# A change to a kernel

A Trainium2 kernel in raw Bass. Each change is traced through the code before it is run; then its result is given, and at the end why.

## The inputs

From the reference program:

~~~python
D_MODEL = 1024
BATCH = 1
SEQ = 256
DEPTH = 1
HEAD_DIM = 64
D_MIX = D_MODEL
MOBA_HEADS = 8
MOBA_BLOCK = 256
MOBA_TOPK = 3
DIFF_HEADS = 4
DIFF_V_DIM = 2 * HEAD_DIM
Q_BLOCK = 128
MOBA_W = MOBA_HEADS * HEAD_DIM
DIFF_QK_W = DIFF_HEADS * 2 * HEAD_DIM
DIFF_V_W = DIFF_HEADS * DIFF_V_DIM
PROJ_COLS = 3 * MOBA_W + 2 * DIFF_QK_W + DIFF_V_W
SPLITS = (MOBA_W, 2 * MOBA_W, 3 * MOBA_W, 3 * MOBA_W + DIFF_QK_W, 3 * MOBA_W + 2 * DIFF_QK_W)
PEER_HEADS = 8
PEER_N_KEYS = 128
PEER_N_EXPERTS = PEER_N_KEYS * PEER_N_KEYS
PEER_D_QUERY = 256
PEER_D_HALF = PEER_D_QUERY // 2
PEER_TOPK = 16
PEER_CHUNK = 128
RMS_EPS = 1e-6
kernel_name = 'hybrid_moba_diffattn_peer_layer'
_drawn_inputs = setup_inputs
def setup_inputs(seed: int = 0) -> dict:
    key = jax.random.key(seed)
    ks = jax.random.split(key, 13)
    f32 = jnp.float32
    def nrm(k, shape, scale):
        return jax.random.normal(k, shape, f32) * scale
    def gain(k, shape):
        return 1.0 + 0.02 * jax.random.normal(k, shape, f32)
    return {
        'x': nrm(ks[0], (BATCH, SEQ, D_MODEL), 1.0),
        'norm1_g': gain(ks[1], (DEPTH, D_MODEL)),
        'w_in': nrm(ks[2], (DEPTH, D_MODEL, PROJ_COLS), D_MODEL ** -0.5),
        'moba_qk_norm_g': gain(ks[3], (DEPTH, 2, HEAD_DIM)),
        'diff_qk_norm_g': gain(ks[4], (DEPTH, 2, HEAD_DIM)),
        'diff_lambda': nrm(ks[5], (DEPTH, 4, HEAD_DIM), 0.1),
        'diff_subln_g': gain(ks[6], (DEPTH, DIFF_V_DIM)),
        'w_out': nrm(ks[7], (DEPTH, D_MIX, D_MODEL), D_MIX ** -0.5),
        'norm2_g': gain(ks[8], (DEPTH, D_MODEL)),
        'peer_w_query': nrm(ks[9], (DEPTH, D_MODEL, PEER_HEADS * PEER_D_QUERY), D_MODEL ** -0.5),
        'peer_sub_keys': nrm(ks[10], (DEPTH, PEER_HEADS, 2, PEER_N_KEYS, PEER_D_HALF), PEER_D_HALF ** -0.5),
        'peer_u': nrm(ks[11], (DEPTH, PEER_N_EXPERTS, D_MODEL), D_MODEL ** -0.5),
        'peer_v': nrm(ks[12], (DEPTH, PEER_N_EXPERTS, D_MODEL), 0.3),
    }
def setup_inputs(seed=0):
    import zlib
    import numpy as np
    out = dict(_drawn_inputs(seed))
    spreads = {}
    factors = {'moba_qk_norm_g': 5.768, 'diff_qk_norm_g': 3.136, 'diff_subln_g': 3.366, 'norm2_g': 3.195}
    for name, (base, spread) in spreads.items():
        noise = np.random.default_rng([zlib.crc32(name.encode()), seed]).standard_normal(out[name].shape)
        drawn = base * np.exp(spread * noise) if base else spread * noise
        out[name] = __import__('jax').numpy.asarray(drawn.astype(out[name].dtype))
    for name, factor in factors.items():
        out[name] = (out[name] * factor).astype(out[name].dtype)
    return out
~~~

## The kernel

This version passes the check below. Parts that the changes do not touch are left out, as marked.

~~~python
import math
from contextlib import ExitStack
import concourse.bass as bass
from concourse import mybir
F32 = mybir.dt.float32
F32R = mybir.dt.float32r
U32 = mybir.dt.uint32
BF16 = mybir.dt.bfloat16
ALU = mybir.AluOpType
ACT = mybir.ActivationFunctionType
AX = mybir.AxisListType
P = 128
SEQ = 256
D = 1024
HALVES = SEQ // P
KD = D // P
HEAD = 64
MOBA_HEADS = 8
DIFF_HEADS = 4
COLS = 512
TOPK = 16
PEER_HEADS = 8
N_KEYS = 128
SLOTS = PEER_HEADS * TOPK
HP = PEER_HEADS * 2
TILES = N_KEYS
EPS = 1e-6
LAM_INIT = 0.8 - 0.6 * math.exp(-0.3 * 0)
MASKED = -1.0e30
REMOVED = -3.0e38
W_LOADS = 4
W_PARTS = 3
CHUNK = 4 * COLS
PROJ_CHUNKS = 12
W_CHUNKS = PROJ_CHUNKS + 4 + 8
TAIL_TILES = 4
GATE_TILES = 16
LAG = TAIL_TILES + GATE_TILES
assert LAG % 4 == 0 and TILES % 4 == 0
CAND_ROWS = 17
BLOCK_ORDER = [3, 4, 5, 0, 1, 2]
QK_TURN = {0: 0, 1: 1, 3: 2, 4: 3}
QK_TENSOR = [2, 3, 0, 1]
INSTANCES = MOBA_HEADS + 2 * DIFF_HEADS
MIXES = MOBA_HEADS + DIFF_HEADS
TOK_STEP = 8
GROUP = 2
G1, G2, GQK, GSUB = 0, 8, 16, 20
N_GAINS = 21
def layer(nc, x, norm1_g, w_in, moba_g, diff_g, diff_lambda, subln_g, w_out, norm2_g, w_query, sub_keys,
          peer_u, peer_v, out):
    keep = ExitStack()
    base = (nc.sbuf_base + 31) // 32 * 32
    class Region:
        def __init__(self, at):
            self.at = at
        def put(self, name, shape, dt=F32):
            t = nc.alloc_sbuf_tensor_at(name, shape, dt, offset=self.at)
            size = 2 if dt == BF16 else 4
            for n in shape[1:]:
                size *= n
            self.at += (size + 31) // 32 * 32
            return t
    whole = Region(base)
    ident = whole.put("ident", [P, P])
    gains = whole.put("gains", [P, N_GAINS])
    routes = whole.put("routes", [P, 5, SEQ], BF16)
    xn_hi = whole.put("xn_hi", [P, KD, SEQ], F32R)
    xn_lo = whole.put("xn_lo", [P, KD, SEQ], F32R)
    stream_at = whole.at
    u_raw = whole.put("u_raw", [P, 2, D])
    v_raw = whole.put("v_raw", [P, 2, D])
    ut_hi_at = whole.at
    ut_hi = whole.put("ut_hi", [P, 2, KD, P], F32R)
    ut_lo = whole.put("ut_lo", [P, 2, KD, P], F32R)
    h_out = whole.put("h_out", [P, 2, SEQ])
    h_in = whole.put("h_in", [P, 2, SEQ])
    split_at = whole.at
    act_hi = whole.put("act_hi", [P, 2, SEQ], F32R)
    act_lo = whole.put("act_lo", [P, 2, SEQ], F32R)
    v_hi = whole.put("v_hi", [P, 2, D], F32R)
    v_lo = whole.put("v_lo", [P, 2, D], F32R)
    whole.at += 2048
    arena_at = whole.at
    gate_m = whole.put("gate_m", [P, SEQ, N_KEYS])
    over = Region(split_at)
    hot = over.put("hot", [P, 2, 2, N_KEYS, TOK_STEP], BF16)
    gated1 = over.put("gated1", [P, 2, 3, N_KEYS, TOK_STEP], BF16)
    key_no = over.put("key_no", [P, N_KEYS, TOK_STEP], BF16)
    assert over.at <= arena_at
    over = Region(ut_hi_at)
    ut_plain = over.put("ut_plain", [P, 2, KD, P])
    over = Region(split_at)
    qT = over.put("qT", [P, 2, SEQ])
    over = Region(arena_at)
    w_raw = over.put("w_raw", [P, W_LOADS, CHUNK])
    w_hi = over.put("w_hi", [P, W_PARTS, 4, COLS], F32R)
    under_feat = Region(over.at)
    qk_raw = under_feat.put("qk_raw", [P, HALVES, COLS])
    squares = under_feat.put("squares", [P, 2, COLS])
    featT = over.put("featT", [P, KD, SEQ])
    skT = over.put("skT", [P, HP, N_KEYS])
    routing_at = over.at
    bias_t = over.put("bias_t", [P, MOBA_HEADS, 3 * P])
    v_sb = over.put("v_sb", [P, 2, HALVES, COLS])
    x_sb = over.put("x_sb", [P, HALVES, D])
# ... lines 107 to 114 left out
    for name, n in (("ssq", 2), ("ms", 2), ("sd", 2), ("rstd", 2), ("dots", 2), ("edots", 2), ("lam", 2),
                    ("qk_ss", 64), ("qk_ms", 64), ("qk_sd", 64), ("qk_rs", 64), ("nmax", 32), ("sums", 32),
                    ("rsum", 32), ("rlam", 8), ("d_ss", 8), ("d_ms", 8), ("d_sd", 8), ("d_rs", 8),
                    ("ssq2", 4), ("ms2", 2), ("sd2", 2), ("rstd2", 2), ("ssq2s", 2), ("unused", 2)):
        tiny[name] = over.put("t_" + name, [P, n])
    assert over.at <= arena_at + 4 * SEQ * N_KEYS
    over = Region(stream_at)
    qkT = over.put("qkT", [P, 4, 4, SEQ])
    normed = over.put("normed", [P, 2, COLS])
    expd = over.put("expd", [P, 4, 3 * P])
    mixed = over.put("mixed", [P, 2, 3 * P])
    w_lo = over.put("w_lo", [P, W_PARTS, 4, COLS], F32R)
    assert over.at <= arena_at
    over = Region(routing_at)
    scores = over.put("scores", [P, HALVES, HP, N_KEYS])
    key_val = over.put("key_val", [P, HALVES, HP, TOPK])
    key_idx = over.put("key_idx", [P, HALVES, HP, TOPK], U32)
    cand = over.put("cand", [P, 2, HALVES, CAND_ROWS * 8])
    best = over.put("best", [P, HALVES, PEER_HEADS, TOPK])
    pos = over.put("pos", [P, HALVES, PEER_HEADS, TOPK], U32)
    key_idb = over.put("key_idb", [P, 2, 2, TOPK, HALVES, GROUP], BF16)
    pos_u = over.put("pos_u", [P, 2, TOPK, HALVES, GROUP], U32)
    pos_b = over.put("pos_b", [P, 3, TOPK, HALVES, GROUP], BF16)
    match = over.put("match", [P, 2, 2, TOPK, HALVES * GROUP * TOPK], BF16)
    iota16 = over.put("iota16", [P, TOPK, HALVES * GROUP * TOPK], BF16)
# ... lines 140 to 144 left out
    with keep:
        h_spill = nc.dram_tensor("h_spill", (TILES, P, SEQ), F32, kind="Internal").ap()
        ps = [keep.enter_context(nc.psum_tensor(f"bank{i}", [P, COLS], F32)) for i in range(8)]
        def sem(name):
            return keep.enter_context(nc.semaphore(name))
# ... lines 150 to 152 left out
        sk_loaded = sem("sk_loaded")
        w_loaded = [sem(f"w_loaded{i}") for i in range(W_LOADS)]
        u_loaded = [sem(f"u_loaded{i}") for i in range(2)]
        v_loaded = [sem(f"v_loaded{i}") for i in range(2)]
# ... lines 157 to 172 left out
        feat_ready = [sem("feat_ready_even"), sem("feat_ready_odd")]
        w_hi_done = sem("w_hi_done")
        w_lo_done = sem("w_lo_done")
        proj_done = sem("proj_done")
        w_used = sem("w_used")
# ... lines 178 to 207 left out
        x2_done = sem("x2_done")
# ... lines 209 to 212 left out
        xn_lo_done = sem("xn_lo_done")
        query_done = sem("query_done")
        query_ready = sem("query_ready")
        scores_done = sem("scores_done")
# ... lines 217 to 242 left out
        def need(eng, s, value):
            if not isinstance(value, int) or value > 0:
                eng.wait_ge(s, value)
        def w_source(j):
            if j >= PROJ_CHUNKS + 4:
                c = j - PROJ_CHUNKS - 4
                return w_query[0, :, c * 256:(c + 1) * 256].rearrange("(k p) n -> p k n", p=P)
            w, kh = divmod(j, 2)
            m, c = (w_in, BLOCK_ORDER[w]) if w < 6 else (w_out, w - 6)
            if w >= 6:
                kh = 1 - kh
            return m[0, kh * COLS:(kh + 1) * COLS, c * COLS:(c + 1) * COLS].rearrange("(k p) n -> p k n", p=P)
        def instance(n):
            if n < MOBA_HEADS:
                return 0, 1, n // 2, HEAD * (n % 2), n
            i, j = divmod(n - MOBA_HEADS, 2)
            return 2, 3, i, HEAD * j, 2 * i + 1
        def normalise(eng, q):
            eng.tensor_tensor(normed[:, q % 2, :].rearrange("p (h d) -> p h d", d=HEAD),
                              qk_raw[:, q % 2, :].rearrange("p (h d) -> p h d", d=HEAD),
                              tiny["qk_rs"][:, 8 * q:8 * q + 8].unsqueeze(2).to_broadcast([P, 8, HEAD]), ALU.mult)\
               .then_inc(normed_ready, 1)
# ... lines 265 to 279 left out
        def group_bank(w, h):
            return h + 2 if w == 0 else h
        def tail_bank(s):
            return 2 if s == TAIL_TILES - 1 else 2 + s % 2
        first_v = TILES - LAG
        def v_slot(q):
            if q < 2:
                return v_raw[:, q, :], v_hi[:, q, :], v_lo[:, q, :]
            return (u_raw[:, q - 2, :], ut_hi[:, q - 2, :, :].rearrange("p k n -> p (k n)"),
                    ut_lo[:, q - 2, :, :].rearrange("p k n -> p (k n)"))
        def v_arrival(q, e4):
            if q < 2:
                return v_loaded[q], e4 * 16 + (first_v // 2 * 16 + 16)
            return vx_loaded[q - 2], e4 * 16 + 16
        block = keep.enter_context(nc.Block())
        @block.sync
        def _(sp):
            for h in range(HALVES):
                sp.dma_start(x_sb[:, h, :], x[0, h * P:(h + 1) * P, :]).then_inc(x_loaded[h], 16)
            for j in range(W_CHUNKS):
                if j >= W_LOADS:
                    sp.wait_ge(w_lo_done if j - W_LOADS < PROJ_CHUNKS + 4 else w_used, j - W_LOADS + 1)
                n = 4 if j < PROJ_CHUNKS + 4 else KD
                sp.dma_start(w_raw[:, j % W_LOADS, :].rearrange("p (k n) -> p k n", k=n), w_source(j))\
                  .then_inc(w_loaded[j % W_LOADS], 16)
                if j == 0:
                    rows = [(G1, KD, norm1_g[0].rearrange("(r c) -> r c", c=P)), (G2, KD, norm2_g[0].rearrange("(r c) -> r c", c=P)),
# ... lines 307 to 316 left out
            def load_u(t, p, held=True):
                if held:
                    sp.wait_ge(ut_done, 2 * t - 2)
                sp.dma_start(u_raw[:, p, :], peer_u[0, bass.ds(t * P, P), :]).then_inc(u_loaded[p], 16)
            def load_v(t, p, held=True):
                if held:
                    sp.wait_ge(v_lo_done, t - 1)
                sp.dma_start(v_raw[:, p, :], peer_v[0, bass.ds(t * P, P), :]).then_inc(v_loaded[p], 16)
            def store_h(t, p):
                sp.wait_ge(gelu_done, t + 1)
                sp.dma_start(h_spill[bass.ds(t, 1), :, :].rearrange("a p c -> (a p) c"), h_out[:, p, :])\
                  .then_inc(h_stored[p], 16)
            def load_h(t, p, held=True):
                if held:
                    sp.wait_ge(act_lo_done, t - 1)
                sp.wait_ge(h_stored[p], (t - p) * 8 + 16)
                sp.dma_start(h_in[:, p, :], h_spill[bass.ds(t, 1), :, :].rearrange("a p c -> (a p) c"))\
                  .then_inc(h_loaded[p], 16)
            sp.wait_ge(w_used, PROJ_CHUNKS + 4)
            load_u(0, 0, False)
            load_u(1, 1, False)
# ... lines 338 to 410 left out
            def link(ins):
                links[0] += 1
                ins.then_inc(pool_link, 1)
                pool.wait_ge(pool_link, links[0])
# ... lines 415 to 417 left out
                resolve(pool, link, q)
                pool.sem_inc(resolved, 1)
        @block.scalar
        def _(act):
            act.wait_ge(ident_ready, 1)
            act.activation(tiny["unused"][:, :], ident[:, 0:2], ACT.Sqrt)
            for h in range(HALVES):
                act.wait_ge(x_loaded[h], 16)
                act.activation(scaled[:, h, :], x_sb[:, h, :], ACT.Square, accum_out=tiny["ssq"][:, h:h + 1])\
                   .then_inc(ssq_done, 1)
            def w_upper(j):
                act.wait_ge(w_loaded[j % W_LOADS], 16 * (j // W_LOADS + 1))
                need(act, w_used, j - W_PARTS + 1)
                act.activation(w_hi[:, j % W_PARTS, :, :].rearrange("p k n -> p (k n)"), w_raw[:, j % W_LOADS, :], ACT.Copy)\
                   .then_inc(w_hi_done, 1)
            act.wait_ge(ms_ready, 1)
            act.activation(tiny["sd"][:, :], tiny["ms"][:, :], ACT.Sqrt).then_inc(sd_ready, 1)
            def feat_upper(at, pair, bank, gain):
                act.wait_ge(feat_done, at)
                for i in range(2):
                    k = 2 * pair + i
                    ins = act.activation(xn_hi[:, k, :], ps[bank][:, i * SEQ:(i + 1) * SEQ], ACT.Copy,
                                         scale=gain(k))
                ins.then_inc(xn_hi_done, 1)
            w_upper(0)
            act.wait_ge(gainsT_done, 1)
            act.activation(gains[:, :], ps[0][:, 0:N_GAINS], ACT.Copy).then_inc(gains_ready, 1)
# ... lines 445 to 450 left out
            for pair in range(4):
                feat_upper(pair + 1, pair, 4 + pair, lambda k: gains[:, G1 + k:G1 + k + 1])
            w_upper(1)
            def group_copies(w):
                for h in range(HALVES):
                    if h == 0:
                        act.wait_ge(proj_done, w + 1)
                    else:
                        act.wait_ge(w_used, 2 * w + 2)
                    if w in QK_TURN:
                        need(act, normed_ready, 2 * QK_TURN[w] + h - 1)
                        to = qk_raw[:, h, :]
                    else:
                        to = v_sb[:, 1 - w // 3, h, :]
                    act.activation(to, ps[group_bank(w, h)][:, :], ACT.Copy).then_inc(copied, 1)
            def qkT_evac(q, bank):
                b, h = QK_TENSOR[q // 2], q % 2
                act.wait_ge(qkT_done, q + 1)
                act.activation(qkT[:, b, :, h * P:(h + 1) * P], ps[bank][:, :].rearrange("p (b t) -> p b t", b=4),
                               ACT.Copy, scale=gains[:, GQK + b:GQK + b + 1]).then_inc(qkT_ready, 1)
            def skT_evac(j, bank):
                act.wait_ge(skT_done, j + 1)
                act.activation(skT[:, 4 * j:4 * j + 4, :], ps[bank][:, :].rearrange("p (a n) -> p a n", a=4), ACT.Copy)\
                   .then_inc(skT_ready, 1)
            def exponentials(n, slot, row):
                for h, lo, hi in ((0, 0, P), (1, P, 3 * P)):
                    c = h * INSTANCES + n
                    ins = act.activation(expd[:, slot, lo:hi], logits[:, row, lo:hi], ACT.Exp,
                                         bias=tiny["nmax"][:, c:c + 1], accum_out=tiny["sums"][:, c:c + 1])
                return ins
            def d_exps(i):
                for j in range(2):
                    act.wait_ge(d_nmax_ready, 2 * i + j + 1)
                    need(act, mixed_ready, i - 1)
                    exponentials(MOBA_HEADS + 2 * i + j, 2 * (i % 2) + j, j).then_inc(d_exp_done, 1)
            def d_probs_evac(i):
                act.wait_ge(d_probsT_done, i + 1)
                need(act, d_heads_done, i - 1)
                act.activation(probsT[:, i % 2, :], ps[5][:, 0:3 * P], ACT.Copy).then_inc(d_probsT_ready, 1)
            for j in range(PROJ_CHUNKS):
# ... lines 491 to 517 left out
                if turn is not None:
                    cols = slice(16 * turn, 16 * turn + 16)
                    act.wait_ge(qk_ms_ready, turn + 1)
                    act.activation(tiny["qk_sd"][:, cols], tiny["qk_ms"][:, cols], ACT.Sqrt).then_inc(qk_sd_ready, 1)
                if j == PROJ_CHUNKS - 1:
                    act.wait_ge(d_ms_ready, 1)
# ... lines 524 to 537 left out
            def mix_upper(at, pair):
                act.wait_ge(feat_done, at)
                act.activation(xn_hi[:, 2 * pair:2 * pair + 2, :].rearrange("p k t -> p (k t)"), ps[pair][:, :], ACT.Copy,
                               scale=1.0 if pair < 2 else gains[:, GSUB:GSUB + 1]).then_inc(xn_hi_done, 1)
            mix_upper(5, 2)
            mix_upper(6, 3)
            def exps(n):
                act.wait_ge(nmax_ready, n + 1)
                need(act, probsT_done, n - 3)
                exponentials(n, n % 4, n % 2).then_inc(exp_done, 1)
            def probs_evac(m):
                act.wait_ge(probsT_done, m + 1)
                need(act, heads_done, m - 1)
                act.activation(probsT[:, m % 2, :], ps[2 + m % 2][:, 0:3 * P], ACT.Copy).then_inc(probsT_ready, 1)
            exps(0)
            for m in range(MOBA_HEADS):
# ... lines 554 to 556 left out
                if m == 1:
                    w_upper(14)
            for pair in (0, 1):
                mix_upper(6 + pair + 1, pair)
            w_upper(15)
            act.activation(tiny["unused"][:, :], tiny["sd"][:, :], ACT.Sqrt)
            for h in range(HALVES):
                for c in range(2):
                    act.wait_ge(x2_done, 2 * h + c + 1)
                    act.activation(scaled[:, h, c * COLS:(c + 1) * COLS], ps[4 + 2 * h + c][:, :], ACT.Square,
                                   accum_out=tiny["ssq2"][:, 2 * h + c:2 * h + c + 1]).then_inc(ssq_done, 1)
                act.wait_ge(ms_ready, h + 2)
                act.activation(tiny["sd2"][:, h:h + 1], tiny["ms2"][:, h:h + 1], ACT.Sqrt).then_inc(sd_ready, 1)
            act.wait_ge(rstd2_ready, 2)
            act.activation(scaled[:, 1, COLS:D], ps[7][:, :], ACT.Copy, scale=tiny["rstd2"][:, 1:2]).then_inc(x2_scaled, 1)
            for pair in (0, 2):
                act.wait_ge(feat_done, 8 + pair + 1)
                for k in (2 * pair, 2 * pair + 1):
                    ins = act.activation(featT[:, k, :], ps[(pair + 2) % 4][:, (k % 2) * SEQ:(k % 2 + 1) * SEQ], ACT.Copy,
                                         scale=gains[:, G2 + k:G2 + k + 1])
                ins.then_inc(feat_ready[0], 1)
            for pair in range(4):
                act.wait_ge(feat_ready[pair % 2], pair // 2 + 1)
                act.activation(xn_hi[:, 2 * pair:2 * pair + 2, :], featT[:, 2 * pair:2 * pair + 2, :], ACT.Copy)\
                   .then_inc(xn_hi_done, 1)
            def scores_evac(hp):
                act.wait_ge(scores_done, hp + 1)
                act.activation(scores[:, :, hp, :], ps[hp % 2][:, 0:SEQ].rearrange("p (h n) -> p h n", h=2), ACT.Copy)\
                   .then_inc(scores_ready, 1)
            for hp in range(HP):
                act.wait_ge(query_done, hp + 1)
                if hp >= 2:
                    act.wait_ge(scores_done, hp - 1)
                act.activation(qT[:, hp % 2, :], ps[2 + hp % 2][:, 0:SEQ], ACT.Copy).then_inc(query_ready, 1)
                if hp == 0:
                    scores_evac(0)
                elif hp > 1:
                    scores_evac(hp - 1)
            scores_evac(HP - 1)
            def ut_split_half(t, p, b):
                need(act, ut_done, 2 * t + (b + 1))
                if b == 0:
                    need(act, h_done, t - 1)
                act.activation(ut_hi[:, p, 4 * b:4 * b + 4, :].rearrange("p a b -> p (a b)"), ps[b][:, :], ACT.Copy)\
                   .then_inc(ut_hi_done, 1)
            def ut_split(t, p):
                ut_split_half(t, p, 0)
                ut_split_half(t, p, 1)
            def gelu(t, p, bank):
                need(act, h_done, t + 1)
                need(act, h_stored[p], (t - p) * 8)
                act.activation(h_out[:, p, :], ps[bank][:, 0:SEQ], ACT.Gelu).then_inc(gelu_done, 1)
            def v_split(t, p):
                need(act, act_done, t + 1)
                need(act, v_used, t - 1)
                act.activation(act_hi[:, p, :], h_in[:, p, :], ACT.Copy).then_inc(act_hi_done, 1)
                need(act, v_loaded[p], (t - p) * 8 + 16)
                act.activation(v_hi[:, p, :], v_raw[:, p, :], ACT.Copy).then_inc(v_hi_done, 1)
            def ut_copy(t, p):
                for b in range(2):
                    need(act, ut_done, 2 * t + (b + 1))
                    if b == 0:
                        need(act, h_done, t - 1)
                    act.activation(ut_plain[:, p, 4 * b:4 * b + 4, :].rearrange("p a b -> p (a b)"), ps[b][:, :], ACT.Copy)\
                       .then_inc(ut_hi_done, 1)
            ut_copy(0, 0)
            for s in range(TAIL_TILES):
                t = s + 1
                if t < TAIL_TILES:
                    ut_copy(t, t % 2)
                else:
                    ut_split(t, t % 2)
                gelu(s, s % 2, tail_bank(s))
# ... lines 630 to 632 left out
            def gate_evac(i, n):
                act.wait_ge(gate_done, 4 * i + (n + 1))
                act.activation(gate_m[:, bass.ds(i * 16 + 4 * n, 4), :].rearrange("p a b -> p (a b)"), ps[3][:, :],
                               ACT.Copy).then_inc(gate_ready, 1)
            def gate_step(i, p, first):
                s = i + TAIL_TILES
                ut_split_half(s + 1, 1 - p, 0)
                if not first:
                    gate_evac(i - 1, 2)
                ut_split_half(s + 1, 1 - p, 1)
                if not first:
                    gate_evac(i - 1, 3)
                gate_evac(i, 0)
                gelu(s, p, 2)
                gate_evac(i, 1)
# ... lines 648 to 672 left out
            def last_v_split(q, e4):
                t = e4 * 4 + (first_v + q)
                raw, hi, _ = v_slot(q)
                act.wait_ge(*v_arrival(q, e4))
                if isinstance(e4, int):
                    act.wait_ge(v_used, t - 1)
                else:
                    act.wait_ge(v_used, t - 3)
                act.activation(hi, raw, ACT.Copy).then_inc(v_hi_done, 1)
                act.wait_ge(act_done, t + 1)
                act.wait_ge(v_used, t - 1)
                act.activation(act_hi[:, q % 2, :], h_in[:, q % 2, :], ACT.Copy).then_inc(act_hi_done, 1)
# ... lines 685 to 698 left out
        def _(dve):
            steps = [0]
            def mark(ins):
                steps[0] += 1
                ins.then_inc(dve_step, 1)
                return steps[0]
            def link(ins):
                dve.wait_ge(dve_step, mark(ins))
            dve.wait_ge(ssq_done, 2)
            dve.tensor_scalar(tiny["ms"][:, :], tiny["ssq"][:, :], 1.0 / D, EPS, ALU.mult, ALU.add).then_inc(ms_ready, 1)
            dve.wait_ge(sd_ready, 1)
            link(dve.reciprocal(tiny["rstd"][:, :], tiny["sd"][:, :]))
            for h in range(HALVES):
                dve.tensor_scalar(scaled[:, h, :], x_sb[:, h, :], tiny["rstd"][:, h:h + 1], None, ALU.mult)\
                   .then_inc(scaled_ready, 1)
            def w_rest(j):
                dve.wait_ge(w_hi_done, j + 1)
                dve.tensor_tensor(w_lo[:, j % W_PARTS, :, :].rearrange("p k n -> p (k n)"), w_raw[:, j % W_LOADS, :],
                                  w_hi[:, j % W_PARTS, :, :].rearrange("p k n -> p (k n)").bitcast(F32), ALU.subtract)\
                   .then_inc(w_lo_done, 1)
            def feat_rest(at, pair, bank, gain):
                dve.wait_ge(xn_hi_done, at)
                for i in range(2):
                    k = 2 * pair + i
                    src, hi = ps[bank][:, i * SEQ:(i + 1) * SEQ], xn_hi[:, k, :].bitcast(F32)
                    ins = dve.scalar_tensor_tensor(xn_lo[:, k, :], src, gain(k), hi, ALU.mult, ALU.subtract)
                ins.then_inc(xn_lo_done, 1)
            w_rest(0)
            for pair in range(4):
                feat_rest(pair + 1, pair, 4 + pair, lambda k: gains[:, G1 + k:G1 + k + 1])
            w_rest(1)
            dve.wait_ge(lam_loaded, 16)
            for i in range(2):
# ... lines 732 to 735 left out
            def bias_and_max(n, bank, row):
                table = instance(n)[4]
                link(dve.tensor_tensor(logits[:, row, :], ps[bank][:, 0:3 * P], bias_t[:, table, :], ALU.add))
                for h, lo, hi in ((0, 0, P), (1, P, 3 * P)):
                    c = h * INSTANCES + n
                    ins = dve.tensor_reduce(tiny["nmax"][:, c:c + 1], logits[:, row, lo:hi], AX.X, ALU.max, negate=True)
                return ins
            def d_bias_and_max(i):
                for j in range(2):
                    dve.wait_ge(d_logits_done, 2 * i + j + 1)
                    need(dve, d_exp_done, 2 * (i - 1) + j + 1)
                    bias_and_max(MOBA_HEADS + 2 * i + j, 2 + j, j).then_inc(d_nmax_ready, 1)
# ... lines 748 to 816 left out
            def mix_rest(at, pair):
                dve.wait_ge(xn_hi_done, at)
                lo = xn_lo[:, 2 * pair:2 * pair + 2, :].rearrange("p k t -> p (k t)")
                hi = xn_hi[:, 2 * pair:2 * pair + 2, :].rearrange("p k t -> p (k t)").bitcast(F32)
                if pair < 2:
                    ins = dve.tensor_tensor(lo, ps[pair][:, :], hi, ALU.subtract)
                else:
                    ins = dve.scalar_tensor_tensor(lo, ps[pair][:, :], gains[:, GSUB:GSUB + 1], hi, ALU.mult, ALU.subtract)
                ins.then_inc(xn_lo_done, 1)
            for n in range(MOBA_HEADS):
                dve.wait_ge(logits_done, n + 1)
# ... lines 828 to 832 left out
                if n == 3:
                    w_rest(14)
            dve.wait_ge(exp_done, MOBA_HEADS)
            for h in range(HALVES):
# ... lines 837 to 846 left out
            for pair in (0, 1):
                mix_rest(6 + pair + 1, pair)
            w_rest(15)
            for h in range(HALVES):
                dve.wait_ge(ssq_done, 2 + 2 * h + 2)
                link(dve.tensor_tensor(tiny["ssq2s"][:, h:h + 1], tiny["ssq2"][:, 2 * h:2 * h + 1],
                                       tiny["ssq2"][:, 2 * h + 1:2 * h + 2], ALU.add))
                dve.tensor_scalar(tiny["ms2"][:, h:h + 1], tiny["ssq2s"][:, h:h + 1], 1.0 / D, EPS, ALU.mult, ALU.add)\
                   .then_inc(ms_ready, 1)
                dve.wait_ge(sd_ready, h + 2)
                dve.reciprocal(tiny["rstd2"][:, h:h + 1], tiny["sd2"][:, h:h + 1]).then_inc(rstd2_ready, 1)
                dve.wait_ge(rstd2_ready, h + 1)
                for c in range(2 - h):
                    dve.tensor_scalar(scaled[:, h, c * COLS:(c + 1) * COLS], ps[4 + 2 * h + c][:, :],
                                      tiny["rstd2"][:, h:h + 1], None, ALU.mult).then_inc(x2_scaled, 1)
            for pair in (1, 3):
                dve.wait_ge(feat_done, 8 + pair + 1)
                for k in (2 * pair, 2 * pair + 1):
                    ins = dve.tensor_scalar(featT[:, k, :], ps[(pair + 2) % 4][:, (k % 2) * SEQ:(k % 2 + 1) * SEQ],
                                            gains[:, G2 + k:G2 + k + 1], None, ALU.mult)
                ins.then_inc(feat_ready[1], 1)
            for pair in range(4):
                dve.wait_ge(xn_hi_done, 8 + pair + 1)
                dve.tensor_tensor(xn_lo[:, 2 * pair:2 * pair + 2, :], featT[:, 2 * pair:2 * pair + 2, :],
                                  xn_hi[:, 2 * pair:2 * pair + 2, :].bitcast(F32), ALU.subtract).then_inc(xn_lo_done, 1)
            def top_keys(hp):
                dve.wait_ge(scores_ready, hp + 1)
                at = [0, 0]
                for r in range(2):
                    val = [key_val[:, h, hp, 8 * r:8 * r + 8] for h in range(HALVES)]
                    for h in range(HALVES):
                        if r:
                            dve.wait_ge(dve_step, at[h])
                        at[h] = mark(dve.max(val[h], scores[:, h, hp, :]))
                    for h in range(HALVES):
                        dve.wait_ge(dve_step, at[h])
                        last = mark(dve.max_index(key_idx[:, h, hp, 8 * r:8 * r + 8], val[h], scores[:, h, hp, :]))
                        if r == 0:
                            at[h] = mark(dve.match_replace(scores[:, h, hp, :], val[h], scores[:, h, hp, :], REMOVED))
                return at[1], last
            def top_candidates(i, values_at):
                dve.wait_ge(dve_step, values_at)
                v1, v2 = key_val[:, :, 2 * i, :], key_val[:, :, 2 * i + 1, :]
                mark(dve.tensor_tensor(cand[:, i % 2, :, 0:TOPK], v1[:, :, 0:1].to_broadcast([P, HALVES, TOPK]), v2, ALU.add))
                grid = [P, HALVES, TOPK - 1, 8]
                link(dve.tensor_tensor(cand[:, i % 2, :, TOPK:].rearrange("p h (a b) -> p h a b", b=8),
                                       v1[:, :, 1:].unsqueeze(3).to_broadcast(grid),
                                       v2[:, :, 0:8].unsqueeze(2).to_broadcast(grid), ALU.add))
                at = [0, 0]
                for r in range(2):
                    top = slice(8 * r, 8 * r + 8)
                    for h in range(HALVES):
                        if r:
                            dve.wait_ge(dve_step, at[h])
                        at[h] = mark(dve.max(best[:, h, i, top], cand[:, i % 2, h, :]))
                    for h in range(HALVES):
                        dve.wait_ge(dve_step, at[h])
                        last = mark(dve.max_index(pos[:, h, i, top], best[:, h, i, top], cand[:, i % 2, h, :]))
                        if r == 0:
                            at[h] = mark(dve.match_replace(cand[:, i % 2, h, :], best[:, h, i, top], cand[:, i % 2, h, :],
                                                           REMOVED))
                return last
            def places(q):
                heads = slice(GROUP * q, GROUP * q + GROUP)
                need(dve, resolved, q - 1)
                for a in range(2):
# ... lines 913 to 922 left out
                link(dve.tensor_scalar(add, row, 1.0, 8.0, ALU.is_equal, ALU.mult))
                link(dve.tensor_tensor(b_of, place, add, ALU.add))
                slots = HALVES * GROUP * TOPK
                dve.tensor_tensor(match[:, q % 2, :, :, :],
                                  pos_b[:, 0:2, :, :, :].rearrange("p a s h g -> p a (s h g)").unsqueeze(2)
                                  .to_broadcast([P, 2, TOPK, slots]),
                                  iota16[:, :, :].unsqueeze(1).to_broadcast([P, 2, TOPK, slots]), ALU.is_equal)\
                   .then_inc(places_ready, 1)
                dve.wait_ge(places_ready, q + 1)
            dve.wait_ge(iota_ready, 2)
            for hp in range(HP):
                values_at, last = top_keys(hp)
                if hp % 2:
                    last = top_candidates(hp // 2, values_at)
                if hp % (2 * GROUP) == 2 * GROUP - 1:
                    dve.wait_ge(dve_step, last)
                    places(hp // (2 * GROUP))
            wide = [P, HALVES, PEER_HEADS, TOPK]
            dve.tensor_tensor(gexp[:, :, :, :], best[:, :, :, :], best[:, :, :, 0:1].to_broadcast(wide), ALU.subtract)\
               .then_inc(gexp_in, 1)
            resolve(dve, link, PEER_HEADS // GROUP - 1)
            dve.wait_ge(gexp_done, 1)
            link(dve.tensor_reduce(gsum[:, 0, :, :], gexp[:, :, :, :], AX.X, ALU.add))
            link(dve.reciprocal(gsum[:, 1, :, :], gsum[:, 0, :, :]))
            for h in range(HALVES):
# ... lines 948 to 950 left out
            def ut_rest_half(t, p, b):
                need(dve, ut_hi_done, 2 * t + (b + 1))
                if b == 0:
                    need(dve, h_done, t - 1)
                dve.tensor_tensor(ut_lo[:, p, 4 * b:4 * b + 4, :].rearrange("p a b -> p (a b)"), ps[b][:, :],
                                  ut_hi[:, p, 4 * b:4 * b + 4, :].rearrange("p a b -> p (a b)").bitcast(F32),
                                  ALU.subtract).then_inc(ut_lo_done, 1)
            def ut_rest(t, p):
                ut_rest_half(t, p, 0)
                ut_rest_half(t, p, 1)
# ... lines 961 to 971 left out
            def hot_rows(i, p, b, first):
                if not first:
                    dve.wait_ge(gate_done, 4 * i + (2 * b - 2))
                cols = bass.ds(i * 16 + b * TOK_STEP, TOK_STEP)
                def rows(a, n):
                    return routes[:, a:a + n, cols].unsqueeze(2).to_broadcast([P, n, N_KEYS, TOK_STEP])
                dve.tensor_tensor(hot[:, b, :, :, :], key_no[:, :, :].unsqueeze(1).to_broadcast([P, 2, N_KEYS, TOK_STEP]),
                                  rows(0, 2), ALU.is_equal).then_inc(hot_ready, 1)
                t = i + (TAIL_TILES + 1)
                if not first:
# ... lines 982 to 985 left out
                dve.tensor_tensor(gated1[:, b, :, :, :],
                                  hot[:, b, 0, :, :].unsqueeze(1).to_broadcast([P, 3, N_KEYS, TOK_STEP]),
                                  rows(2, 3), ALU.mult).then_inc(hot_ready, 1)
                if first and b:
                    ut_rest_half(t, p, 1)
            def gate_step(i, p, first):
                for b in range(2):
                    hot_rows(i, 1 - p, b, first)
# ... lines 994 to 998 left out
            def gated(t, p):
                need(dve, h_loaded[p], (t - p) * 8 + 16)
                dve.tensor_tensor(h_in[:, p, :], h_in[:, p, :],
                                  gate_m[:, :, bass.ds(t, 1)].rearrange("p c a -> p (c a)"), ALU.mult).then_inc(act_done, 1)
            def v_rest(t, p):
                need(dve, act_hi_done, t + 1)
                need(dve, v_used, t - 1)
                dve.tensor_tensor(act_lo[:, p, :], h_in[:, p, :], act_hi[:, p, :].bitcast(F32), ALU.subtract)\
                   .then_inc(act_lo_done, 1)
                need(dve, v_hi_done, t + 1)
                dve.tensor_tensor(v_lo[:, p, :], v_raw[:, p, :], v_hi[:, p, :].bitcast(F32), ALU.subtract)\
                   .then_inc(v_lo_done, 1)
# ... lines 1011 to 1030 left out
            def last_v_rest(q, e4):
                t = e4 * 4 + (first_v + q)
                raw, hi, lo = v_slot(q)
                gated(t, q % 2)
                dve.wait_ge(v_hi_done, t + 1)
                dve.tensor_tensor(lo, raw, hi.bitcast(F32), ALU.subtract).then_inc(v_lo_done, 1)
                dve.wait_ge(act_hi_done, t + 1)
                dve.tensor_tensor(act_lo[:, q % 2, :], h_in[:, q % 2, :], act_hi[:, q % 2, :].bitcast(F32), ALU.subtract)\
                   .then_inc(act_lo_done, 1)
# ... lines 1040 to 1047 left out
        def _(pe):
            mm = pe.matmul
            pe.wait_ge(ident_ready, 1)
            def feat_transposes(pair, bank):
                for i in range(2):
                    k = 2 * pair + i
                    for h in range(HALVES):
                        ins = pe.transpose(ps[bank][:, i * SEQ + h * P:i * SEQ + (h + 1) * P],
                                           scaled[:, h, k * P:(k + 1) * P], ident[:, :])
                ins.then_inc(feat_done, 1)
# ... lines 1058 to 1063 left out
            def chunk_products(j, kh, h, bank, start, stop, ks=range(4)):
                for k in ks:
                    for n, (a, b) in enumerate(((xn_hi, w_hi), (xn_hi, w_lo), (xn_lo, w_hi))):
                        ins = mm(ps[bank][:, :], a[:, 4 * kh + k, h * P:(h + 1) * P], b[:, j % W_PARTS, k, :],
                                 start=start and k == 0 and n == 0, stop=stop and k == 3 and n == 2)
                return ins
            def qk_transposes(q, bank):
                pe.wait_ge(normed_ready, q + 1)
                for b in range(4):
                    ins = pe.transpose(ps[bank][:, b * P:(b + 1) * P], normed[:, q % 2, b * P:(b + 1) * P], ident[:, :])
                ins.then_inc(qkT_done, 1)
            def key_transposes(j, bank):
                for i in range(4):
                    ins = pe.transpose(ps[bank][:, i * P:(i + 1) * P], sk_nat[:, 4 * j + i, :], ident[:, :])
                ins.then_inc(skT_done, 1)
            def logits_of(n, bank):
                q, k, b, r, _ = instance(n)
                rows = slice(r, r + HEAD)
                mm(ps[bank][:, 0:P], qkT[rows, q, b, 0:P], qkT[rows, k, b, 0:P], start=True, stop=True)
                return mm(ps[bank][:, P:3 * P], qkT[rows, q, b, P:SEQ], qkT[rows, k, b, :], start=True, stop=True)
            def probs_transposes(src, bank):
                for i in range(3):
                    ins = pe.transpose(ps[bank][:, i * P:(i + 1) * P], src[:, i * P:(i + 1) * P], ident[:, :])
                return ins
            def times_values(pT, kind, bank, cols):
                mm(ps[bank][:, cols], pT[:, 0:P], v_sb[:, kind, 0, cols], start=True, stop=True)
                mm(ps[bank + 1][:, cols], pT[:, P:2 * P], v_sb[:, kind, 0, cols], start=True, stop=False)
                return mm(ps[bank + 1][:, cols], pT[:, 2 * P:3 * P], v_sb[:, kind, 1, cols], start=False, stop=True)
            def diff_stage(s):
                if s >= 2:
                    pe.wait_ge(mixed_ready, s - 1)
                    need(pe, d_probsT_ready, s - 2)
                    probs_transposes(mixed[:, s % 2, :], 5).then_inc(d_probsT_done, 1)
                if s < DIFF_HEADS:
                    for j in range(2):
                        need(pe, d_nmax_ready, 2 * (s - 1) + j + 1)
                        logits_of(MOBA_HEADS + 2 * s + j, 2 + j).then_inc(d_logits_done, 1)
                if s >= 2:
                    pe.wait_ge(d_probsT_ready, s - 1)
                    times_values(probsT[:, s % 2, :], 1, 6, slice((s - 2) * P, (s - 1) * P)).then_inc(d_heads_done, 1)
            for j in range(PROJ_CHUNKS):
                w, kh = divmod(j, 2)
                pe.wait_ge(w_hi_done if j < 2 else w_lo_done, j + 1)
                if j < 2:
                    for n in range(3):
                        if n == 1:
                            pe.wait_ge(w_lo_done, j + 1)
                        for k in range(4):
                            if k % 2 == 0 and n != 1:
                                pe.wait_ge((xn_hi_done, None, xn_lo_done)[n], 2 * kh + k // 2 + 1)
                            for h in range(HALVES):
                                a, b = (xn_hi, xn_hi, xn_lo)[n], (w_hi, w_lo, w_hi)[n]
                                ins = mm(ps[group_bank(0, h)][:, :], a[:, 4 * kh + k, h * P:(h + 1) * P], b[:, j, k, :],
                                         start=j == 0 and n == 0 and k == 0, stop=j == 1 and n == 2 and k == 3)
                                if h == 0 and j == 1 and n == 2 and k == 3:
                                    ins.then_inc(proj_done, 1)
                    ins.then_inc(w_used, 1)
                for h in range(HALVES if j >= 2 else 0):
                    if kh == 0 and w > 1:
                        pe.wait_ge(copied, 2 * w + h - 1)
                    ins = chunk_products(j, kh, h, group_bank(w, h), kh == 0, kh == 1)
                    if h:
                        ins.then_inc(w_used, 1)
                    elif kh:
                        ins.then_inc(proj_done, 1)
# ... lines 1129 to 1158 left out
            def moba_values(m):
                pe.wait_ge(probsT_ready, m + 1)
                if m == 0:
                    pe.wait_ge(skT_ready, 4)
                times_values(probsT[:, m % 2, :], 0, 4, slice(m * HEAD, (m + 1) * HEAD)).then_inc(heads_done, 1)
            def x_into(h):
                for c in range(2):
                    mm(ps[4 + 2 * h + c][:, :], ident[:, :], x_sb[:, h, c * COLS:(c + 1) * COLS], start=True, stop=False)
            def diff_out(n):
                c, k = divmod(n, 4)
                if k == 0:
                    pe.wait_ge(w_lo_done, PROJ_CHUNKS + 2 * c + 1)
                if n == 0:
                    pe.wait_ge(xn_lo_done, 6)
                chunk_products(PROJ_CHUNKS + 2 * c, 1, 1, 6 + c, False, False, [k])
            for n in range(2):
# ... lines 1175 to 1204 left out
            for h in range(HALVES):
                for c in range(2):
                    j = PROJ_CHUNKS + 2 * c
                    if h == 0:
                        pe.wait_ge(w_lo_done, j + 1)
                        chunk_products(j, 1, 0, 4 + c, False, False).then_inc(w_used, 1)
                        pe.wait_ge(w_lo_done, j + 2)
                        if c == 0:
                            pe.wait_ge(xn_lo_done, 8)
                    chunk_products(j + 1, 0, h, 4 + 2 * h + c, False, True).then_inc(x2_done, 1)
            pe.wait_ge(x2_done, 4)
            pe.sem_inc(w_used, 1)
            pe.sem_inc(w_used, 1)
            for h in range(HALVES):
                pe.wait_ge(x2_scaled, 2 * h + 2)
# ... lines 1220 to 1226 left out
            def key_scores(hp):
                pe.wait_ge(query_ready, hp + 1)
                if hp >= 2:
                    pe.wait_ge(scores_ready, hp - 1)
                for h in range(HALVES):
                    ins = mm(ps[hp % 2][:, h * P:(h + 1) * P], qT[:, hp % 2, h * P:(h + 1) * P], skT[:, hp, :],
                             start=True, stop=True)
                ins.then_inc(scores_done, 1)
            for hp in range(HP):
                c = hp % 2
                j = PROJ_CHUNKS + 4 + hp // 2
                if c == 0:
                    pe.wait_ge(w_loaded[j % W_LOADS], 16 * (j // W_LOADS + 1))
                if hp >= 2:
                    pe.wait_ge(query_ready, hp - 1)
                for k in range(KD):
                    if hp == 0 and k % 2 == 0:
                        pe.wait_ge(feat_ready[k // 2 % 2], k // 4 + 1)
                    ins = mm(ps[2 + hp % 2][:, 0:SEQ], w_raw[:, j % W_LOADS, 2 * k * P + c * P:2 * k * P + (c + 1) * P],
                             featT[:, k, :], start=k == 0, stop=k == KD - 1)
                ins.then_inc(query_done, 1)
                if c == 1:
                    pe.wait_ge(query_done, hp + 1)
                    pe.sem_inc(w_used, 1)
                if hp == 0:
                    key_scores(0)
                elif hp > 1:
                    key_scores(hp - 1)
            key_scores(HP - 1)
            def transposes(t, p, halves=(0, 1), plain=False):
                if 0 in halves:
                    need(pe, u_loaded[p], (t - p) * 8 + 16)
                for b in halves:
                    if plain:
                        need(pe, ut_hi_done, 2 * t + (b - 1))
                    else:
                        need(pe, ut_lo_done, 2 * t + (b - 1 - 2 * TAIL_TILES))
                    for i in range(4):
                        k = 4 * b + i
                        ins = pe.transpose(ps[b][:, i * P:(i + 1) * P], u_raw[:, p, k * P:(k + 1) * P], ident[:, :])
                    ins.then_inc(ut_done, 1)
            def x_dot_u(t, p, bank, ks):
                for k in ks:
                    for n, (a, b) in enumerate(((ut_hi, xn_hi), (ut_hi, xn_lo), (ut_lo, xn_hi))):
                        ins = mm(ps[bank][:, 0:SEQ], a[:, p, k, :], b[:, k, :], start=k == 0 and n == 0,
                                 stop=k == KD - 1 and n == 2)
                if KD - 1 in ks:
                    ins.then_inc(h_done, 1)
            def times_v(t, p, q=None, last=False):
                need(pe, act_lo_done, t + 1)
                need(pe, v_lo_done, t + 1)
                _, hi, lo = v_slot(p if q is None else q)
                for h in range(HALVES):
                    for a, b in ((act_hi, hi), (act_hi, lo), (act_lo, hi)):
                        for c in range(2):
                            ins = mm(ps[4 + 2 * h + c][:, :], a[:, p, h * P:(h + 1) * P], b[:, c * COLS:(c + 1) * COLS],
                                     start=False, stop=True, skip_group_check=True)
                    if last and h == 0:
                        ins.then_inc(y_half_done, 1)
                ins.then_inc(v_used, 1)
            pe.wait_ge(xn_lo_done, 12)
            pe.wait_ge(scores_ready, HP)
            transposes(0, 0, plain=True)
# ... lines 1290 to 1308 left out
            def gate_tokens(i, n, first=False):
                b = n // 2
                if n % 2 == 0:
                    pe.wait_ge(hot_ready, 4 * i + (2 * b + 2))
                if not first:
                    pe.wait_ge(gate_ready, 4 * i + n)
                for j in range(4):
                    tok = 4 * (n % 2) + j
                    for a in range(3):
                        ins = mm(ps[3][:, j * P:(j + 1) * P], hot[:, b, 1, :, tok], gated1[:, b, a, :, tok],
                                 start=a == 0, stop=a == 2)
                ins.then_inc(gate_done, 1)
# ... lines 1321 to 1355 left out
            def full_step(s, p, last=False):
                if not last:
                    transposes(s + 1, 1 - p)
                need(pe, ut_lo_done, 2 * s + (2 - 2 * TAIL_TILES))
                need(pe, gelu_done, s - 1)
                x_dot_u(s, p, 2 + p, range(KD))
                times_v(s - LAG, p)
# ... lines 1363 to 1372 left out
_INS = ['x', 'norm1_g', 'w_in', 'moba_qk_norm_g', 'diff_qk_norm_g', 'diff_lambda', 'diff_subln_g', 'w_out', 'norm2_g',
        'peer_w_query', 'peer_sub_keys', 'peer_u', 'peer_v']
def kernel(**inputs):
# ... lines 1376 to 1381 left out
    for name in _INS:
        a = _np.ascontiguousarray(inputs[name])
        arrays[f"in_{name}_dram"] = a
        args.append(nc.dram_tensor(f"in_{name}_dram", a.shape, _mybir.dt.from_np(a.dtype), kind="ExternalInput").ap())
    args.append(nc.dram_tensor("out_0_dram", (1, SEQ, D), _mybir.dt.float32, kind="ExternalOutput").ap())
# ... lines 1387 to 1390 left out
~~~

## The check

Each version is built for the chip and then run in the instruction-level simulator with its race detector on. The run must end, and the outputs must be finite and agree with the reference within bounds. A version can fail by a data race, a semaphore race, a deadlock, NaN or inf, wrong values, a read of memory that it has not written, or a refusal by the build. The simulator fills memory that was never written with NaN and refuses most reads of bytes that still belong to an earlier tile.

## Change 1, to the kernel above

~~~diff
--- before.py
+++ after.py
@@ -32,6 +32,7 @@
 W_PARTS = 3
 CHUNK = 4 * COLS
 PROJ_CHUNKS = 12
+SPLIT_QUERIES = (17, 18, 19)
 W_CHUNKS = PROJ_CHUNKS + 4 + 8
 TAIL_TILES = 4
 GATE_TILES = 16
@@ -427,7 +428,10 @@
                    .then_inc(ssq_done, 1)
             def w_upper(j):
                 act.wait_ge(w_loaded[j % W_LOADS], 16 * (j // W_LOADS + 1))
-                need(act, w_used, j - W_PARTS + 1)
+                if j < PROJ_CHUNKS + 4:
+                    need(act, w_used, j - W_PARTS + 1)
+                else:
+                    act.wait_ge(x2_done, {17: 2, 18: 4, 19: 3}[j])
                 act.activation(w_hi[:, j % W_PARTS, :, :].rearrange("p k n -> p (k n)"), w_raw[:, j % W_LOADS, :], ACT.Copy)\
                    .then_inc(w_hi_done, 1)
             act.wait_ge(ms_ready, 1)
@@ -567,6 +571,8 @@
                                    accum_out=tiny["ssq2"][:, 2 * h + c:2 * h + c + 1]).then_inc(ssq_done, 1)
                 act.wait_ge(ms_ready, h + 2)
                 act.activation(tiny["sd2"][:, h:h + 1], tiny["ms2"][:, h:h + 1], ACT.Sqrt).then_inc(sd_ready, 1)
+                if h == 0:
+                    w_upper(SPLIT_QUERIES[0])
             act.wait_ge(rstd2_ready, 2)
             act.activation(scaled[:, 1, COLS:D], ps[7][:, :], ACT.Copy, scale=tiny["rstd2"][:, 1:2]).then_inc(x2_scaled, 1)
             for pair in (0, 2):
@@ -592,6 +598,8 @@
                     scores_evac(0)
                 elif hp > 1:
                     scores_evac(hp - 1)
+                if hp < 2:
+                    w_upper(SPLIT_QUERIES[hp + 1])
             scores_evac(HP - 1)
             def ut_split_half(t, p, b):
                 need(act, ut_done, 2 * t + (b + 1))
@@ -712,7 +720,7 @@
                 dve.tensor_scalar(scaled[:, h, :], x_sb[:, h, :], tiny["rstd"][:, h:h + 1], None, ALU.mult)\
                    .then_inc(scaled_ready, 1)
             def w_rest(j):
-                dve.wait_ge(w_hi_done, j + 1)
+                dve.wait_ge(w_hi_done, j + 1 if j < PROJ_CHUNKS + 4 else j)
                 dve.tensor_tensor(w_lo[:, j % W_PARTS, :, :].rearrange("p k n -> p (k n)"), w_raw[:, j % W_LOADS, :],
                                   w_hi[:, j % W_PARTS, :, :].rearrange("p k n -> p (k n)").bitcast(F32), ALU.subtract)\
                    .then_inc(w_lo_done, 1)
@@ -859,6 +867,8 @@
                 for c in range(2 - h):
                     dve.tensor_scalar(scaled[:, h, c * COLS:(c + 1) * COLS], ps[4 + 2 * h + c][:, :],
                                       tiny["rstd2"][:, h:h + 1], None, ALU.mult).then_inc(x2_scaled, 1)
+                if h == 0:
+                    w_rest(SPLIT_QUERIES[0])
             for pair in (1, 3):
                 dve.wait_ge(feat_done, 8 + pair + 1)
                 for k in (2 * pair, 2 * pair + 1):
@@ -932,6 +942,8 @@
             dve.wait_ge(iota_ready, 2)
             for hp in range(HP):
                 values_at, last = top_keys(hp)
+                if hp < 2:
+                    w_rest(SPLIT_QUERIES[hp + 1])
                 if hp % 2:
                     last = top_candidates(hp // 2, values_at)
                 if hp % (2 * GROUP) == 2 * GROUP - 1:
@@ -1239,11 +1251,21 @@
                     pe.wait_ge(w_loaded[j % W_LOADS], 16 * (j // W_LOADS + 1))
                 if hp >= 2:
                     pe.wait_ge(query_ready, hp - 1)
-                for k in range(KD):
-                    if hp == 0 and k % 2 == 0:
-                        pe.wait_ge(feat_ready[k // 2 % 2], k // 4 + 1)
-                    ins = mm(ps[2 + hp % 2][:, 0:SEQ], w_raw[:, j % W_LOADS, 2 * k * P + c * P:2 * k * P + (c + 1) * P],
-                             featT[:, k, :], start=k == 0, stop=k == KD - 1)
+                y = ps[2 + hp % 2][:, 0:SEQ]
+                if j in SPLIT_QUERIES:
+                    pe.wait_ge(w_lo_done, j)
+                    pe.wait_ge(xn_lo_done, 12)
+                    for k in range(KD):
+                        rows, cols = k // 2, slice((k % 2) * 2 * P + c * P, (k % 2) * 2 * P + (c + 1) * P)
+                        for n, (a, b) in enumerate(((w_hi, xn_hi), (w_hi, xn_lo), (w_lo, xn_hi))):
+                            ins = mm(y, a[:, j % W_PARTS, rows, cols], b[:, k, :], start=k == 0 and n == 0,
+                                     stop=k == KD - 1 and n == 2)
+                else:
+                    for k in range(KD):
+                        if hp == 0 and k % 2 == 0:
+                            pe.wait_ge(feat_ready[k // 2 % 2], k // 4 + 1)
+                        ins = mm(y, w_raw[:, j % W_LOADS, 2 * k * P + c * P:2 * k * P + (c + 1) * P], featT[:, k, :],
+                                 start=k == 0, stop=k == KD - 1)
                 ins.then_inc(query_done, 1)
                 if c == 1:
                     pe.wait_ge(query_done, hp + 1)
~~~

### Trace

1. The hunks, in order.
- Constant `SPLIT_QUERIES = (17, 18, 19)`.
- `w_upper`: for j of 16 or more the guard becomes `x2_done` 2, 4, 3. It writes `w_hi` slots 17%3=2, 0, 1 from `w_raw` slots 1, 2, 3 and increments `w_hi_done`.
- Scalar: `w_upper(17)` after the h==0 `sd2`; `w_upper(18)` and `w_upper(19)` at the ends of hp=0 and hp=1.
- `w_rest`: waits `w_hi_done` for j instead of j+1, writes `w_lo` slots 2, 0, 1, increments `w_lo_done`.
- Vector: `w_rest(17)` after the h==0 scaling; `w_rest(18)` and `w_rest(19)` after `top_keys(0)` and `top_keys(1)`.
- Tensor: hp=2..7 use three split products into `ps[2 + hp % 2]`, with waits `w_lo_done` at j and `xn_lo_done` at 12.

2. Do the counts fit? Chunks 0 to 15 give 16 increments of `w_hi_done` and `w_lo_done`; chunk 16 is never split. Chunk 17 is therefore the 17th, and waiting for j is right for 17, 18, 19. The sync queue's waits on `w_lo_done` end with j=19 at value 16, so the extra increments upset nothing there.

3. Have the raw chunks arrived? Chunk 17 uses slot 1: `16 * (17 // 4 + 1)` = 80, which loads 1, 5, 9, 13, 17 provide. Its load waits `w_lo_done` 14. Chunks 18 and 19 likewise reach 80 on slots 2 and 3. The refill of slot 1 (chunk 21) waits `w_used` 18, added after hp=3, and hp=3's products come after `w_lo_done` 17. The subtract has finished by then, so the refill is ordered.

4. Are the `w_hi` slots free? Slot 2 last held chunk 14, read by `diff_out` and by h=0, c=1. `x2_done` 2 is set on a later matmul, and matmuls complete in program order according to the Trainium skill's TensorE page. Slot 0 last held chunk 15, whose h=1, c=1 reader sets 4. Slot 1 last held chunk 13, whose h=1, c=0 reader sets 3. The map {17: 2, 18: 4, 19: 3} matches, and the vector engine inherits it through `w_hi_done`. Lines 1175-1204 are left out, but they precede the x2 loop.

5. Is the layout right? A query chunk is 8 rows of 256 elements, 2048 in total; viewed as [4, 512], k falls in row k//2 at column (k%2)*256 + c*128. For k=7, c=1: row 3, columns 384..511. Both matmul operands are F32R, as in the other split products, and N=256. Bank and start/stop flags are consistent: one start at k=0, n=0.

6. Can it deadlock? hp=2 needs `w_lo_done` 17 and `xn_lo_done` 12, both given by the vector engine before `top_keys`. hp=4 needs 18, after `top_keys(0)`, which needs `scores_ready` 1, given at hp=0. hp=6 needs 19, after `top_keys(1)`, which needs `scores_ready` 2 from the scalar engine at hp=2. No cycle appears.

7. Who else owns the `w_lo` bytes this late? The old lifetime ended at the output projection, so the overlays must be added up. Relative to `stream_at`: `u_raw` 0..8192, `v_raw` to 16384, `ut_hi` to 24576, `ut_lo` to 32768, `h_out` to 34816, `h_in` to 36864. So `split_at` is 36864. The overlay at `stream_at` has `qkT` 16384, `normed` 4096 (to 20480), `expd` 6144 (to 26624), `mixed` 3072 (to 29696), then `w_lo` 24576: 29696..54272. Slots of 8192: slot 0 is 29696..37888, slot 1 is 37888..46080, slot 2 is 46080..54272.

8. `over = Region(split_at)` then `qT = over.put("qT", [P, 2, SEQ])` puts `qT` at 36864..38912. `qT[:, 0]` is 36864..37888, the last 1024 bytes of `w_lo` slot 0: row 3, columns 256..511, which is k=7 of chunk 18. `qT[:, 1]` is 37888..38912, the first 1024 bytes of slot 1: k=0 of chunk 19. Slot 2, chunk 17, is untouched.

9. Is there an order that keeps them apart? First trip: `qT[:, 0]` for hp=0 is read by `key_scores(0)`; `w_rest(18)` follows `top_keys(0)`, which waits `scores_ready` 1, hence after that read. This access is ordered.

10. hp=2: the scalar engine writes `qT[:, 0]` after `query_done` 3 and `scores_done` 1. `query_done` 3 comes from the hp=2 products, which wait only `w_lo_done` 17. Nothing makes this write wait for `w_lo_done` 18, and `w_rest(18)` waits only `w_hi_done` 18, signalled at the end of hp=0. The vector write of `w_lo` slot 0 and the scalar write of `qT[:, 0]` are thus unordered in both directions. The same holds at hp=3 for `qT[:, 1]` against `w_rest(19)`.

11. Does another wait close it by a longer path? The scalar engine's own order before the hp=2 write is `w_upper(18)`, `query_done` 2, the hp=1 `qT` write, `w_upper(19)` with `x2_done` 3 and `w_loaded`. None comes from the vector engine after `w_rest(18)`. Nothing closes it.

12. A second pair: at hp=5 the tensor engine reads chunk 18, including k=7 of `w_lo` slot 0, having waited `query_ready` 4. The scalar engine's hp=4 write of `qT[:, 0]` needs only `query_done` 5 and `scores_done` 3. Those also overlap without order. Even with lucky timing, the low part of k=7 in chunk 18 would hold query values by hp=4, so the scores would be wrong as well.

13. Other overlays: `key_no` sits at 57344, past `w_lo`; `ut_plain` occupies 16384..24576, before it; `w_hi` lies in the arena ahead of `featT` and the routing buffers. These close by address.

14. The forecast is a data race between `qT` and `w_lo`, present on every schedule because the ordering edges are missing. It first arises around hp=2, before the damaged values reach an output, and ranks above wrong values.

Verdict before the run: it fails with a data race (chance of passing: 4 in 100).

### Result

The version failed with a data race.

~~~text
RaceCondition: Single-core race (core 0)
WRITE(qT_69) without proper synchronization with prior op WRITE(w_lo_115) which is DVE instruction #173, but this WRITE is only synchronized with DVE instructions through #162.
Prior Instruction I-1673 : DVE TensorTensor wait:S[w_hi_done]>=18 out=[dt.float32r@w_lo_115_set:[[6144, 128], [1, 2048]]] in=[dt.float32@w_raw_70_set+4096:[[8192, 128], [1, 2048]], dt.float32@w_hi_71_set:[[6144, 128], [1, 2048]]] op=AluOpType.subtract  update:S[w_lo_done]++1
Current Instruction I-865 : ACT Activation wait:S[scores_done]>=1 out=[dt.float32@qT_69_set:[[512, 128], [1, 256]]] in=[dt.float32@bank2_set:[[512, 128], [1, 256]], 0, 1, 0] func=ActivationFunctionType.Copy  update:S[query_ready]++1
~~~

## Trying a fix

Steps 8 to 10 found this. The message's prior write, DVE #173 waiting w_hi_done 18, is w_rest(18); the ACT write waiting scores_done 1 is hp=2's qT copy, ordered with DVE only through #162. Giving qT bytes beyond w_lo removes both qT overlaps, including step 12's.

~~~diff
--- before.py
+++ after.py
@@ -92,6 +92,4 @@
     over = Region(ut_hi_at)
     ut_plain = over.put("ut_plain", [P, 2, KD, P])
-    over = Region(split_at)
-    qT = over.put("qT", [P, 2, SEQ])
     over = Region(arena_at)
     w_raw = over.put("w_raw", [P, W_LOADS, CHUNK])
@@ -126,4 +124,5 @@
     mixed = over.put("mixed", [P, 2, 3 * P])
     w_lo = over.put("w_lo", [P, W_PARTS, 4, COLS], F32R)
+    qT = over.put("qT", [P, 2, SEQ])
     assert over.at <= arena_at
     over = Region(routing_at)
~~~

qT moves to 54272..56320 from stream_at, after w_lo and below key_no at 57344; the arena starts at 59392. It now shares bytes with gated1 and v_lo, whose printed writers run on DVE after scores_ready 16 and hence after every qT read. Counts and waits stay unchanged. The remaining risks are a left-out writer in that range and a numerical or ordering fault in the split queries that the race hid. Chance of passing: 88 in 100.

The patched version passed the check.

The pass confirms that `qT` at its new place races with nothing in the simulator; the patched version was not run on a chip. The patch cures the fault: the bytes are disjoint and no wait is added. It gives up no part of the change, and the same move covers both `qT` halves. The forecast left open a left-out writer in the new range; the check met no conflict there.

## Why change 1 failed

The deciding rule, from the Trainium skill's architecture page, is that engines are independent and unsynchronised access to the same memory is a real hazard. Before change 1 the last use of `w_lo` came with chunk 15, before `qT` was written.

A chip is exposed too: depending on the order, chunk 18's weights or the query for `key_scores(2)` can be overwritten. Chip values are not run.

The trace in hindsight. Steps 7, 8 and 10 decided it: the overlay sum and the missing edge at hp=2 hold.

Step 12's "Even with lucky timing, the low part of k=7 in chunk 18 would hold query values by hp=4" is false. The hp=4 `qT` write waits `query_done` 5, so it follows the hp=4 products, and it harms hp=5 only if it lands before that trip's k=7 reads. Earlier, `w_rest(18)` may land after `key_scores(2)` has read. For chunk 18 and `qT[:, 0]`, wrong values depend on timing.

The second pair of step 12 is real in the code but not named by the message; the patched version lacks it, since the bytes are disjoint. The pass also settles, for the simulator, the doubts over counts, layout and deadlock in steps 2 to 6. Step 4 leaned partly on left-out lines.

To carry over. When a change gives a buffer a later use, add up the byte ranges of every overlay on its region, and check for each name live in the new period that its bytes are disjoint from the buffer's or that the conflicting accesses are ordered.
